# A change to a kernel

A Trainium2 kernel in raw Bass. Each change is traced through the code before it is run; then its result is given, and at the end why.

## The inputs

From the reference program:

~~~python
D_MODEL = 2048
BATCH = 1
SEQ = 256
DEPTH = 1
DEC_BATCH = 8
DEC_SEQ = 4
PAST_LEN = 2048
PAGE_SIZE = 128
D_MIX = D_MODEL
D_CONV = D_MIX // 2
D_POOL = D_MIX - D_CONV
CONV_HEADS = 8
CONV_WIDTH = 31
POOL_WINDOWS = (2, 4, 8, 16)
N_POOL_GROUPS = len(POOL_WINDOWS)
POOL_GROUP_DIM = D_POOL // N_POOL_GROUPS
POOL_MAX_W = max(POOL_WINDOWS)
N_EXPERT_GROUPS = 4
EXPERTS_PER_GROUP = 8
N_EXPERTS = N_EXPERT_GROUPS * EXPERTS_PER_GROUP
TOP_K_IN_GROUP = 2
D_EXPERT = 512
PROJ_COLS = 2 * D_CONV + D_POOL
EPS = 1e-6
kernel_name = "hymba_conv_pool_hiermoe_step"
_drawn_inputs = setup_inputs
def setup_inputs(seed: int = 0) -> dict:
    key = jax.random.key(seed)
    ks = jax.random.split(key, 24)
    f = jnp.float32
    nrm = lambda k, shape, s: jax.random.normal(k, shape, f) * s
    return {
        "x_prompt": nrm(ks[0], (BATCH, SEQ, D_MODEL), 1.0),
        "x_sample": nrm(ks[1], (DEC_BATCH, DEC_SEQ, D_MODEL), 1.0),
        "state_conv": nrm(ks[2], (DEPTH, DEC_BATCH, CONV_WIDTH - 1, D_CONV), 0.5),
        "state_pool": nrm(ks[3], (DEPTH, DEC_BATCH, POOL_MAX_W - 1, D_POOL), 1.0),
        "g_mix": 1.0 + nrm(ks[4], (DEPTH, D_MODEL), 0.02),
        "w_in": nrm(ks[5], (DEPTH, D_MODEL, PROJ_COLS), D_MODEL ** -0.5),
        "w_dw": nrm(ks[6], (DEPTH, CONV_WIDTH, D_CONV), CONV_WIDTH ** -0.5),
        "b_dw": nrm(ks[7], (DEPTH, D_CONV), 0.02),
        "ln_g": 1.0 + nrm(ks[8], (DEPTH, D_CONV), 0.02),
        "ln_b": nrm(ks[9], (DEPTH, D_CONV), 0.02),
        "w_pool": nrm(ks[10], (DEPTH, N_POOL_GROUPS, POOL_GROUP_DIM, POOL_GROUP_DIM), POOL_GROUP_DIM ** -0.5),
        "pool_scale": 1.0 + nrm(ks[11], (DEPTH, D_POOL), 0.1),
        "w_out": nrm(ks[12], (DEPTH, D_MIX, D_MODEL), 0.5 * D_MIX ** -0.5),
        "g_ffn": 1.0 + nrm(ks[13], (DEPTH, D_MODEL), 0.02),
        "w_rg": nrm(ks[14], (DEPTH, D_MODEL, N_EXPERT_GROUPS), D_MODEL ** -0.5),
        "b_rg": nrm(ks[15], (DEPTH, N_EXPERT_GROUPS), 0.01),
        "w_re": nrm(ks[16], (DEPTH, D_MODEL, N_EXPERTS), D_MODEL ** -0.5),
        "b_re": nrm(ks[17], (DEPTH, N_EXPERTS), 0.01),
        "w_gate": nrm(ks[18], (DEPTH, N_EXPERTS, D_MODEL, D_EXPERT), D_MODEL ** -0.5),
        "w_up": nrm(ks[19], (DEPTH, N_EXPERTS, D_MODEL, D_EXPERT), D_MODEL ** -0.5),
        "w_down": nrm(ks[20], (DEPTH, N_EXPERTS, D_EXPERT, D_MODEL), D_EXPERT ** -0.5),
        "g_final": 1.0 + nrm(ks[21], (D_MODEL,), 0.02),
    }
def setup_inputs(seed=0):
    import zlib
    import numpy as np
    out = dict(_drawn_inputs(seed))
    spreads = {}
    factors = {'ln_g': 3.552, 'b_rg': 68.228, 'g_final': 21.127, 'ln_b': 10.268, 'b_re': 6.452}
    for name, (base, spread) in spreads.items():
        noise = np.random.default_rng([zlib.crc32(name.encode()), seed]).standard_normal(out[name].shape)
        drawn = base * np.exp(spread * noise) if base else spread * noise
        out[name] = __import__('jax').numpy.asarray(drawn.astype(out[name].dtype))
    for name, factor in factors.items():
        out[name] = (out[name] * factor).astype(out[name].dtype)
    return out
~~~

## The kernel

This version passes the check below. Parts that the changes do not touch are left out, as marked.

~~~python
import concourse.bass as bass
from concourse import mybir
from contextlib import ExitStack
F32 = mybir.dt.float32
I32 = mybir.dt.int32
ALU = mybir.AluOpType
ACT = mybir.ActivationFunctionType
AXX = mybir.AxisListType.X
P = 128
D = 2048
KT = D // P
SEQ, NSEQ, SLEN = 256, 8, 4
NS = NSEQ * SLEN
NTOK = SEQ + NS
TS = (128, 128, 32)
T0 = (0, 128, 256)
TT = len(TS)
LANDING = (2, 0, 1)
assert sum(TS) == NTOK and T0[2] == SEQ and TS[2] == NS
QC = D // 4
CT = 8
DC = CT * P
W, HC = 31, 30
PERC = 2 * W + 4
HP = 15
AEXT = HC + NTOK
ULINE = HP + SEQ + NSEQ * (HP + SLEN)
SM0 = HP + SEQ
NE, NG, EG = 32, 4, 8
FE = 512
NR = NG + NE
EPS = 1e-6
BIG = 1e30
BLK = 64
CAP = 64
OVP = (2 * NTOK // CAP + 1) // 2
PAIRS = NE // 2
NBLK = 2 * (PAIRS + OVP)
PAD = 4096
AWAKE_START = (7, 4, 2)
AWAKE_SCALE = 8
HISTB = (4, 6, 7, 5, 4, 6)
AWAKE_ROUTE = (18, 4, 2)
SELB = (0, 1, 7, 0)
PARTB = ((0, 1, 6, 7), (4, 5, 2, 3))
GU_WORDS = KT * 2 * FE
WD_WORDS = (FE // P) * D
O_HT = 0
O_UL = O_HT + KT * NTOK
O_HIST = O_UL + CT * ULINE
O_ST = O_HIST + CT * NSEQ * HC
O_PROW = O_ST + CT * NTOK
O_AW = O_PROW + DC
O_HW = O_AW + 2 * AEXT
O_ACC = O_HW + 2 * NSEQ * (HC + SLEN)
O_VW = O_ACC + 2 * NTOK
O_SG = O_VW + 2 * NTOK
assert O_SG + 2 * NTOK <= GU_WORDS and CT * NTOK <= GU_WORDS - O_AW
O_MIX = GU_WORDS
O_WDR = O_MIX + CT * NTOK
O_WS = O_HIST
assert 4 * ULINE <= CT * NSEQ * HC
O_YC = O_MIX + KT * NTOK
O_AK = O_YC + CT * NTOK
AK = HC + NS
UK = HP + NS
O_UK = O_AK + CT * AK
# ... lines 68 to 70 left out
WSLOT = KT * 2 * P
class Chain:
    def __init__(self, engine, sem):
        self.engine, self.sem, self.base, self.n = engine, sem, 0, 0
    def step(self, ins):
        ins.then_inc(self.sem, 1)
        self.n += 1
    def link(self, ins):
        self.step(ins)
        self.engine.wait_ge(self.sem, self.base + self.n)
    def loop(self, i, per):
        self.start, self.per = self.base + self.n, per
        self.base, self.n = self.start + i * per, 0
    def end(self, times):
        assert self.n == self.per, (self.n, self.per)
        self.base, self.n = self.start + times * self.per, 0
def hybrid_decoder_step(nc, x_prompt, x_sample, state_conv, state_pool, g_mix, w_in, w_dw, b_dw, ln_g, ln_b,
# ... lines 88 to 90 left out
    with ctx:
        def sb(name, shape, dt=F32):
            return ctx.enter_context(nc.sbuf_tensor(name, shape, dt))
        def sem(name):
            return ctx.enter_context(nc.semaphore(name))
        yexp_dram = nc.dram_tensor("expert_rows", [NTOK * 4, D // 2], F32).ap()
        arena = sb("arena", [P, GU_WORDS + WD_WORDS])
        stage = sb("stage", [P, 2 * WSLOT])
        x1r = sb("x1r", [P, TT, D])
# ... lines 100 to 103 left out
        ident = sb("ident", [P, P])
        ones = sb("ones", [P, P])
        earlier = sb("earlier", [P, P])
        pv = sb("pv", [64, P])
        pvT = sb("pvT", [P, 64])
# ... lines 109 to 112 left out
        lns = sb("lns", [P, 4 * NTOK])
# ... lines 114 to 169 left out
        eid = sb("eid", [P, 2 * OVP, 1])
        eid_i = sb("eid_i", [P, 2 * OVP + 1], I32)
        ps = [ctx.enter_context(nc.psum_tensor(f"bank{b}", [P, 512], F32)) for b in range(8)]
        def words(t, off, n, parts=P):
            return t[0:parts, off:off + n]
        def dyn(t, off, n, parts=P):
            return t[0:parts, bass.DynSlice(off, n)]
        nmean, lnv, lnr, lnt = (words(lns, a * NTOK, NTOK) for a in range(4))
        ylast = words(lns, 0, D // 2)
        hT = words(arena, O_HT, KT * NTOK).rearrange("p (k t) -> p k t", k=KT)
        uline = words(arena, O_UL, CT * ULINE).rearrange("p (j t) -> p j t", j=CT)
        crow = words(arena, O_ST, 2 * DC, 120).rearrange("p (a c) -> p a c", a=2)
        prow = words(arena, O_PROW, DC, 120)
        prod = words(arena, O_ST, 2 * NS * W).rearrange("p (c t w) -> p c t w", c=2, t=NS)
        sT = words(arena, O_ST, CT * NTOK).rearrange("p (j t) -> p j t", j=CT)
        aw = words(arena, O_AW, 2 * AEXT).rearrange("p (c t) -> p c t", c=2)
        hw = words(arena, O_HW, 2 * NSEQ * (HC + SLEN)).rearrange("p (c s t) -> p c s t", c=2, s=NSEQ)
        acc = words(arena, O_ACC, 2 * NTOK).rearrange("p (c t) -> p c t", c=2)
        vw = words(arena, O_VW, 2 * NTOK).rearrange("p (c t) -> p c t", c=2)
        sg = words(arena, O_SG, 2 * NTOK).rearrange("p (c t) -> p c t", c=2)
        sqw = words(arena, O_AW, CT * NTOK).rearrange("p (j t) -> p j t", j=CT)
        mixT = words(arena, O_MIX, KT * NTOK).rearrange("p (k t) -> p k t", k=KT)
        ws = words(arena, O_WS, 4 * ULINE).rearrange("p (a j t) -> p a j t", a=2, j=2)
        yc = words(arena, O_YC, CT * NTOK).rearrange("p (j t) -> p j t", j=CT)
# ... lines 194 to 200 left out
        wsl = [words(stage, a * WSLOT, WSLOT).rearrange("p (k c) -> p k c", k=KT) for a in range(2)]
        xgT = words(stage, 0, D).rearrange("p (k s) -> p k s", k=KT)
        xTk = xT[:, :].rearrange("p (k t) -> p k t", k=KT)
# ... lines 204 to 212 left out
        diag = words(x1w, 0, TT * P).rearrange("p (t c) -> p t c", t=TT)
# ... lines 214 to 224 left out
        pgm, pgf, pbd, plg, plb, pps = (pvT[:, a:b] for a, b in ((0, 16), (16, 32), (32, 40), (40, 48), (48, 56), (56, 64)))
        x_in = [sem(f"x_in{t}") for t in range(TT)]
        pv_in = sem("pv_in")
        gfp_in = sem("gfp_in")
        wdr_in = sem("wdr_in")
        st_in = sem("st_in")
# ... lines 231 to 234 left out
        slot_in = [sem(f"slot_in{a}") for a in range(2)]
# ... lines 236 to 257 left out
        rest_zero = sem("rest_zero")
# ... lines 259 to 263 left out
        pvT_mm = sem("pvT_mm")
        xT_mm = sem("xT_mm")
        rbc_mm = sem("rbc_mm")
        wdT_mm = sem("wdT_mm")
        hist_mm = sem("hist_mm")
        vg_mm = sem("vg_mm")
# ... lines 270 to 283 left out
        pvT_ready = sem("pvT_ready")
        xT_ready = sem("xT_ready")
        wdT_ready = sem("wdT_ready")
        hist_ready = sem("hist_ready")
        v_evac = sem("v_evac")
# ... lines 289 to 298 left out
        exp_done = sem("exp_done")
        sl_ready = sem("sl_ready")
        aT_ready = sem("aT_ready")
        y0_ready = sem("y0_ready")
        act_chain = sem("act_chain")
        dve_chain = sem("dve_chain")
        conv_chain = sem("conv_chain")
        diag_ready = sem("diag_ready")
        hT_ready = sem("hT_ready")
        glu_ready = sem("glu_ready")
        centred = sem("centred")
        half_sum = sem("half_sum")
        sum_ready = sem("sum_ready")
        half_sq = sem("half_sq")
        var_ready = sem("var_ready")
        yn_ready = sem("yn_ready")
        wrs_ready = sem("wrs_ready")
        x1_ready = [sem("x1_ready0"), sem("x1_ready1")]
        act_in = sem("act_in")
# ... lines 318 to 345 left out
        COL = 2 * P
        @block.sync
        def _(sp):
            sp.dma_start(x1r[0:NS, 2, :], xs_rows).then_inc(x_in[2], 16)
            for t in range(2):
                sp.dma_start(x1r[:, t, :], x_prompt[0, T0[t]:T0[t] + P, :]).then_inc(x_in[t], 16)
            sp.dma_start(wsl[0][:, 0:KT // 2, :], win[:, 0:KT // 2, 0:COL]).then_inc(half_in, 16)
            sp.dma_start(wsl[0][:, KT // 2:KT, :], win[:, KT // 2:KT, 0:COL]).then_inc(slot_in[0], 16)
            sp.dma_start(wsl[1], win[:, :, DC:DC + COL]).then_inc(slot_in[1], 16)
            with sp.Fori(1, 4) as g:
                for a in range(2):
                    sp.wait_ge(vg_mm, 4 * g + 2 * a - 2)
                    sp.dma_start(wsl[a], win[:, :, bass.DynSlice(g * COL + a * DC, COL)]).then_inc(slot_in[a], 16)
            for c in range(4):
                sp.wait_ge(vg_mm if c < 2 else u_mm, 14 + 2 * c if c < 2 else 2 * c - 2)
                sp.dma_start(wsl[c % 2], win[:, :, 2 * DC + (3 - c) * COL:2 * DC + (4 - c) * COL]).then_inc(slot_in[c % 2], 16)
            sp.wait_ge(u_mm, 6)
            sp.dma_start(wsl[0][:, 0:CT, :], wpool).then_inc(slot_in[0], 16)
            def load_gu(e, c, g, s=0):
                k = 2 if s == 1 and c == 0 else 8 * c
                w = (wgate, wup)[g][:, bass.DynSlice(e, 1), k:8 * c + 8, :].rearrange("p o k f -> p (o k f)")
                sp.dma_start(wgu[:, c, g, k - 8 * c:8, :].rearrange("p k f -> p (k f)"), w).then_inc(gu_in[c], 16)
            def load_first(e):
                for g, src in ((0, wgate), (1, wup)):
                    w = src[:, bass.DynSlice(e, 1), 0:2, :].rearrange("p o k f -> p (o k f)")
                    sp.dma_start(wgu_first[:, g, :, :].rearrange("p k f -> p (k f)"), w).then_inc(first_in, 16)
            def load_wd_part(e, s, h, j):
                w = wdown[:, bass.DynSlice(e, 1), h, j, :].rearrange("p o d -> p (o d)")
                sp.dma_start(wdn[s][h][:, j * D:(j + 1) * D], w).then_inc(wd_in[s][h], 16)
            def load_wd(e, s, h):
                w = wdown[:, bass.DynSlice(e, 1), h, :, :].rearrange("p o j d -> p (o j d)")
                sp.dma_start(wdn[s][h], w).then_inc(wd_in[s][h], 16)
            for c in range(8):
# ... lines 379 to 382 left out
                else:
                    sp.wait_ge(o_mm, 2 * c - 2)
                sp.dma_start(wsl[(c + 1) % 2], wout[:, :, c * COL:(c + 1) * COL]).then_inc(slot_in[(c + 1) % 2], 16)
                if c == 1:
                    sp.wait_ge(st_out, 16 * 4)
# ... lines 388 to 406 left out
            def gate_up(e, n, s):
                for c in range(2):
                    sp.wait_ge(gu_used, 4 * n + 2 * c - 2)
                    for g in range(2):
                        load_gu(e, c, g, s)
            def first_gate_up(e, n):
                sp.wait_ge(gu_used, 4 * n - 7)
                load_first(e)
            def down(e, n, s):
                for h in range(2):
                    sp.wait_ge(wd_used, 4 * n + 2 * h - 6)
                    load_wd(e, s, h)
            def next_weights(e):
                gate_up(e, e, 1)
                down(e + 1, e + 1, 0)
                gate_up(e + 1, e + 1, 0)
                first_gate_up(e + 2, e + 2)
# ... lines 424 to 449 left out
            for t in range(2):
                for c in range(2):
                    sp.dma_start(yg[:, t, c, :], by_token[T0[t]:T0[t] + P, c * D:(c + 1) * D]).then_inc(yg_in[t][c], 16)
            sp.wait_ge(gu_used, 4 * NE)
            for c in range(2):
                sp.dma_start(yq[:, c, :], by_token[SEQ:NTOK, c * D:(c + 1) * D].rearrange("t (q d) -> q t d", q=4)).then_inc(yq_in[c], 16)
            sp.wait_ge(yq_in[1], 16)
            sp.dma_start(gfin, g_final[None, :].to_broadcast([P, D])).then_inc(gfin_in, 16)
            sp.dma_start(gfq, g_final.rearrange("(q o d) -> q o d", q=4, o=1).to_broadcast([4, NS, QC])).then_inc(gfin_in, 16)
            sp.wait_ge(out_ready, 1)
            sp.dma_start(y_prompt[0, 0:P, :], yg[:, 0, 0, :]).then_inc(fin_out, 16)
# ... lines 461 to 466 left out
            sp.wait_ge(fin_out, 16 * 4)
        @block.tensor
        def _(pe):
            def stay_awake(n, bank=1):
                for _ in range(n):
                    pe.matmul(ps[bank][:, 0:P], ones[:, :], ones[:, :], start=True, stop=True)
            pe.wait_ge(const_ready, 2)
            for i, t in enumerate(LANDING):
                stay_awake(AWAKE_START[i], 6)
                pe.wait_ge(x_in[t], 16)
                n = TS[t]
                for b in range(4):
                    if i:
                        pe.wait_ge(xT_ready, 4 * (i - 1) + b + 1)
                    for k in range(4 * b, 4 * b + 4):
                        last = pe.transpose(ps[b][:, (k % 4) * n:(k % 4 + 1) * n], x1r[0:n, t, k * P:(k + 1) * P], ident[0:n, 0:n])
                    last.then_inc(xT_mm, 1)
            pe.wait_ge(pv_in, 16 * 6)
            pe.transpose(ps[7][:, 0:64], pv[:, :], ident[0:64, 0:64]).then_inc(pvT_mm, 1)
            stay_awake(AWAKE_SCALE, 6)
            pe.wait_ge(diag_ready, 1)
            for t in range(TT):
                last = pe.matmul(ps[4][:, T0[t]:T0[t] + TS[t]], ones[0:TS[t], :], diag[0:TS[t], t, 0:TS[t]], start=True, stop=True)
            last.then_inc(rbc_mm, 1)
            def taps_and_states():
                pe.wait_ge(wdr_in, 16)
                for j in range(CT):
                    last = pe.transpose(ps[5][:, 32 * j:32 * j + W], wdr[:, j * P:(j + 1) * P], ident[0:W, 0:W])
                last.then_inc(wdT_mm, 1)
                pe.wait_ge(st_in, 16 * 3)
                for b in range(4):
                    if b == 3:
                        pe.wait_ge(wdT_ready, 1)
                    for j in (2 * b, 2 * b + 1):
                        for a in range(2):
                            o = (j % 2) * 240 + a * 120
                            last = pe.transpose(ps[HISTB[b]][:, o:o + 120], crow[:, a, j * P:(j + 1) * P], ident[0:120, 0:120])
                    last.then_inc(hist_mm, 1)
                for b in range(2):
                    pe.wait_ge(hist_ready, b + 1)
                    for j in range(4 * b, 4 * b + 4):
                        o = (j % 4) * 120
                        last = pe.transpose(ps[HISTB[4 + b]][:, o:o + 120], prow[:, j * P:(j + 1) * P], ident[0:120, 0:120])
                    last.then_inc(hist_mm, 1)
            def dense(bank, a, cc, rhs, order=range(KT), late=None, each=None, between=None):
                for n, k in enumerate(order):
                    if each:
                        pe.wait_ge(each, k + 1)
                    if late and n == KT // 2:
                        pe.wait_ge(*late)
                    if between and n == KT // 2:
                        between()
                    last = pe.matmul(ps[bank][:, 0:NTOK], wsl[a][:, k, cc * P:(cc + 1) * P], rhs[:, k, :],
                                     start=(n == 0), stop=(n == KT - 1))
                return last
            pe.wait_ge(half_in, 16)
            for cc in range(2):
                dense(cc, 0, cc, hT, late=(slot_in[0], 16) if cc == 0 else None, each=hT_ready if cc == 0 else None).then_inc(vg_mm, 1)
            taps_and_states()
            pe.wait_ge(slot_in[1], 16)
            for cc in range(2):
                dense(2 + cc, 1, cc, hT).then_inc(vg_mm, 1)
            pe.wait_ge(v_evac, 2)
            with pe.Fori(1, 4) as g:
                for a in range(2):
                    pe.wait_ge(slot_in[a], 16 * g + 16)
                    if a:
                        pe.wait_ge(v_evac, 2 * g + 1)
                    for cc in range(2):
                        dense(2 * a + cc, a, cc, hT).then_inc(vg_mm, 1)
                pe.wait_ge(v_evac, 2 * g + 2)
            def channel_sum(bank, parts):
                for j in range(2):
                    last = pe.matmul(ps[bank][:, 0:NTOK], ones[:, :], parts[:, j, :], start=(j == 0), stop=(j == 1))
                return last
            def pool_inputs(m):
                c, r = m % 2, m // 2
                pe.wait_ge(slot_in[c], 16 * (5 + r))
                if r == 0:
                    pe.wait_ge(v_evac if c == 0 else g_evac, CT)
                else:
                    pe.wait_ge(u_evac[c], 2)
                for cc in range(2):
                    dense(2 * c + cc, c, cc, hT).then_inc(u_mm, 1)
            pool_inputs(0)
            pool_inputs(1)
# ... lines 553 to 566 left out
            for b in range(2):
                for j in range(4 * b, 4 * b + 4):
                    last = pe.transpose(ps[2 + b][0:UK, (j % 4) * P:(j % 4 + 1) * P], uk[:, j, :], ident[:, :])
                last.then_inc(st_mm, 1)
            pe.wait_ge(slot_in[0], 16 * 7)
            pe.wait_ge(nmean_ready, 1)
            pe.wait_ge(var_ready, 1)
# ... lines 574 to 584 left out
            def rows_and_router(o, q):
                pe.wait_ge(x1_ready[q % 2], 2 * o + q // 2 + 1)
                if q == 0:
                    pe.wait_ge(row_evac, TT * o + 1)
                for t in range(TT):
                    last = pe.transpose(ps[2 + t][0:TS[t], q * P:(q + 1) * P], x1wk[:, q, T0[t]:T0[t] + TS[t]], ident[:, :])
                last.then_inc(row_mm, 1)
                for t in range(TT):
                    pe.matmul(ps[5 + t][0:TS[t], 0:NR], x1wk[:, q, T0[t]:T0[t] + TS[t]], dyn(wr, (4 * o + q) * NR, NR),
                              start=False, stop=False)
            def projection(o, first=False, last=False):
                for q in range(4):
                    a = 1 - q // 2
                    if q % 2 == 0:
                        pe.wait_ge(slot_in[a], 16 * o + (16 * 7 if a else 16 * 8))
                    if first and q == 0:
                        dense(q % 2, a, q % 2, mixT, order=pooled_first, late=(mix_ready, CT)).then_inc(o_mm, 1)
                    elif last and q == 3:
                        dense(q % 2, a, q % 2, mixT, between=lambda: rows_and_router(3, 2)).then_inc(o_mm, 1)
                        break
                    else:
                        dense(q % 2, a, q % 2, mixT).then_inc(o_mm, 1)
                    if q:
                        rows_and_router(o, q - 1)
# ... lines 609 to 639 left out
            pe.wait_ge(row_evac, 4 * TT + 1)
            pe.wait_ge(rest_zero, 2)
            def select(m, b):
                if b == 0:
                    pe.wait_ge(hot_ready, m + 1)
                if b == 3:
                    pe.wait_ge(xgT_ready, 4 * m + 1)
                for k in range(4 * b, 4 * b + 4):
                    for t in range(TT):
                        last = pe.matmul(ps[SELB[b]][:, (k % 4) * P:(k % 4 + 1) * P], x1r[:, t, k * P:(k + 1) * P], hot[:, t, :],
                                         start=(t == 0), stop=(t == TT - 1))
                last.then_inc(xgT_mm, 1)
            def pair(i, first=False, ahead=True, last=False):
                for s in range(2):
                    n = 2 * i + s
# ... lines 655 to 685 left out
                    def down(q, m):
                        half, j = q // 2, q % 2
                        for h in range(2):
                            mm = pe.matmul(ps[2 + m][BLK * h:BLK * (h + 1), :],
                                           aT[:, j * P + BLK * half:j * P + BLK * (half + 1)],
                                           wdn[s][half][:, j * D + 1024 * h + 512 * m:j * D + 1024 * h + 512 * (m + 1)],
                                           start=(q == 0), stop=(q == 3))
                        return mm
# ... lines 694 to 728 left out
            for t in range(2):
# ... lines 730 to 733 left out
                for m in range(2):
# ... lines 735 to 738 left out
                    for h in range(2):
                        pe.matmul(ps[PARTB[t][2 * m + h]][:, :], lastT[BLK * h:BLK * (h + 1), T0[t]:T0[t] + P],
                                  ylast[BLK * h:BLK * (h + 1), 512 * m:512 * (m + 1)], start=(t == 0), stop=True).then_inc(part_mm, 1)
            pe.wait_ge(yq_in[1], 16)
            pe.wait_ge(part_added, 1)
# ... lines 744 to 749 left out
            pe.wait_ge(part_added, 2)
            pe.matmul(ps[1][:, 0:TT], same_token[:, :], ssb[:, :], start=True, stop=True).then_inc(total_mm, 1)
        @block.scalar
        def _(act):
            vecs = ((g_mix, 0, 16), (g_ffn, 16, 32), (b_dw, 32, 40), (ln_g, 40, 48), (ln_b, 48, 56), (pool_scale, 56, 64))
            for v, a, b in vecs:
                act.dma_start(pv[a:b, :], v[0].rearrange("(j p) -> j p", p=P)).then_inc(pv_in, 16)
            act.wait_ge(const_ready, 2)
            act.activation(ssp[:, 0:1], ones[:, 0:1], ACT.Sqrt)
            for i, t in enumerate(LANDING):
                for b in range(4):
                    act.wait_ge(xT_mm, 4 * i + b + 1)
                    act.copy(xTk[:, 4 * b:4 * b + 4, T0[t]:T0[t] + TS[t]],
                             ps[b][:, 0:4 * TS[t]].rearrange("p (k t) -> p k t", k=4)).then_inc(xT_ready, 1)
            act.wait_ge(act_in, 1)
            act.activation(sq[:, :], va[:, :], ACT.Sqrt).then_inc(sqrt_done, 1)
            act.wait_ge(pvT_mm, 1)
            act.copy(pvT[:, :], ps[7][:, 0:64]).then_inc(pvT_ready, 1)
            def values(g):
                for cc in range(2):
                    act.wait_ge(vg_mm, 4 * g + cc + 1)
                    act.copy(vw[:, cc, :], ps[cc][:, 0:NTOK]).then_inc(v_evac, 1)
            def gates(g):
                for cc in range(2):
                    act.wait_ge(vg_mm, 4 * g + cc + 3)
                    act.activation(sg[:, cc, :], ps[2 + cc][:, 0:NTOK], ACT.Sigmoid).then_inc(g_evac, 1)
                act.wait_ge(glu_ready, 2 * g + 2)
            values(0)
            act.wait_ge(wdT_mm, 1)
            act.copy(wdT3[:, :, 0:W], ps[5][:, 0:256].rearrange("p (j w) -> p j w", j=CT)[:, :, 0:W]).then_inc(wdT_ready, 1)
            act.wait_ge(pvT_ready, 1)
            act.copy(wdT3[:, :, W:32].rearrange("p j o -> p (j o)"), pbd).then_inc(wdT_ready, 1)
            for b in range(4):
                act.wait_ge(hist_mm, b + 1)
                act.copy(words(arena, O_HIST + 480 * b, 480), ps[HISTB[b]][:, 0:480]).then_inc(hist_ready, 1)
            for b in range(2):
                act.wait_ge(hist_mm, 5 + b)
# ... lines 787 to 794 left out
            def pool_line(n):
                c, j = n % 4, CT - 2 - 2 * (n // 2) + n % 2
                act.wait_ge(u_mm, n + 1)
                act.copy(uline[:, j, HP:SM0], ps[c][:, 0:SEQ])
                act.copy(uk[:, j, :], ps[c][:, SEQ - HP:NTOK])
                act.copy(uline[:, j, SM0:ULINE].rearrange("p (s t) -> p s t", s=NSEQ)[:, :, HP:HP + SLEN],
                         ps[c][:, SEQ:NTOK].rearrange("p (s t) -> p s t", s=NSEQ)).then_inc(u_evac[c // 2], 1)
# ... lines 802 to 805 left out
            act.wait_ge(centred, 1)
            act.activation(words(arena, O_AW, CT * NTOK), words(arena, O_YC, CT * NTOK), ACT.Square).then_inc(squared, 1)
            pool_line(6)
            pool_line(7)
# ... lines 810 to 819 left out
            for n, (b, r) in enumerate(((6, AK), (7, AK), (2, UK), (3, UK))):
                act.wait_ge(st_mm, n + 1)
                act.copy(strow[0:r, n // 2, (n % 2) * 512:(n % 2 + 1) * 512], ps[b][0:r, :]).then_inc(st_ready, 1)
            act.wait_ge(st_ready, 4)
            act.dma_start(conv_p[0, 0], strow[0:HC, 0, :]).then_inc(st_out, 16)
# ... lines 825 to 828 left out
            def row_squares(o, q0, q1, col):
                act.wait_ge(row_mm, 4 * o + q1)
                for t in range(TT):
                    act.activation(ysb[0:TS[t], t % 2, (t // 2) * 512 + q0 * P:(t // 2) * 512 + q1 * P], ps[2 + t][0:TS[t], q0 * P:q1 * P], ACT.Square,
                                   accum_out=dyn(ssp, 5 * t + col, 1, TS[t])).then_inc(act_chain, 1)
            with act.Fori(0, 3) as o:
                row_squares(o, 0, 4, o)
# ... lines 836 to 839 left out
            for t in range(TT):
                act.copy(x1p[0:TS[t], t, 96:128, :], ps[2 + t][0:TS[t], :].rearrange("r (p k) -> r p k", k=KT)).then_inc(row_evac, 1)
            act.wait_ge(act_in, 3)
            act.activation(r4b[:, :, :], r4[:, :, :], ACT.Exp).then_inc(exp_done, 1)
# ... lines 844 to 846 left out
            for q in range(4):
                act.copy(x1q[NS * q:NS * (q + 1), :].rearrange("r (p k) -> r p k", k=KT), x1p[0:NS, 2, 32 * q:32 * (q + 1), :]).then_inc(x1q_ready, 1)
            def pair(i, first=False, last=False):
                for s in range(2):
# ... lines 851 to 855 left out
                    act.wait_ge(at_mm, n + 1)
                    act.copy(aT[:, :], ps[6][:, 0:256]).then_inc(aT_ready, 1)
                    if first and s == 0:
                        act.wait_ge(dst_ready, 2)
# ... lines 860 to 874 left out
            with act.If(n_over > 0):
                with act.Fori(0, OVP) as j:
                    pair(PAIRS + j)
            act.activation(preload[:, :], ones[:, 0:1], ACT.Sqrt).then_inc(act_over, 1)
            act.copy(x1n.rearrange("r (p k) -> r p k", k=KT), x1p[:, 1, :, :]).then_inc(x1n_ready, 1)
            def root(n, a, b):
                act.wait_ge(act_in, 5 + n)
                act.activation(sq[:, a:b], va[:, a:b], ACT.Sqrt).then_inc(sqrt_done, 1)
            for t in range(2):
                for c, to in ((0, ss), (1, ssp)):
                    act.wait_ge(part_added, 4 * t + 4 if c else 4 * t + 3)
                    act.activation(yg[:, t, 1, c * (D // 2):(c + 1) * (D // 2)], yg[:, t, 0, c * (D // 2):(c + 1) * (D // 2)],
                                   ACT.Square, accum_out=to[:, t:t + 1]).then_inc(act_chain, 1)
# ... lines 888 to 893 left out
        def _(dve):
            ch = Chain(dve, dve_chain)
            link = ch.link
            def rsqrt(v, root, r, tmp, n):
                dve.wait_ge(sqrt_done, n)
                link(dve.reciprocal(r, root))
                link(dve.tensor_tensor(tmp, r, r, ALU.mult))
                link(dve.scalar_tensor_tensor(out=tmp, in0=tmp, scalar=-0.5, in1=v, op0=ALU.mult, op1=ALU.mult))
                link(dve.scalar_tensor_tensor(out=r, in0=tmp, scalar=1.5, in1=r, op0=ALU.add, op1=ALU.mult))
            for a, b in ((NS, 2 * NS), (2 * NS, P)):
                dve.memset(x1r[a:b, 2, :], 0.0).then_inc(rest_zero, 1)
            link(dve.memset(ss[:, :], 0.0))
            for t in LANDING:
                dve.wait_ge(x_in[t], 16)
                n = TS[t]
                link(dve.tensor_tensor_reduce(out=words(arena, O_MIX, D, n), in0=x1r[0:n, t, 0:D], in1=x1r[0:n, t, 0:D],
                                              scale=1.0, scalar=0.0, op0=ALU.mult, op1=ALU.add, accum_out=ss[0:n, t:t + 1]))
            dve.tensor_scalar(va[:, :], ss[:, :], 1.0 / D, EPS, ALU.mult, ALU.add).then_inc(act_in, 1)
            dve.wait_ge(act_in, 1)
            rsqrt(va[:, :], sq[:, :], rs[:, :], tn[:, :], 1)
            dve.wait_ge(const_ready, 1)
            for t in range(TT):
                last = dve.tensor_scalar(diag[0:TS[t], t, 0:TS[t]], ident[0:TS[t], 0:TS[t]], rs[0:TS[t], t:t + 1], None, ALU.mult)
            last.then_inc(diag_ready, 1)
            dve.wait_ge(pvT_ready, 1)
            dve.wait_ge(rbc_mm, 1)
            for k in range(KT):
                if k % 4 == 0:
                    dve.wait_ge(xT_ready, 4 * (TT - 1) + k // 4 + 1)
                dve.scalar_tensor_tensor(out=hT[:, k, :], in0=xTk[:, k, :], scalar=pgm[:, k:k + 1], in1=ps[4][:, 0:NTOK],
                                         op0=ALU.mult, op1=ALU.mult).then_inc(hT_ready, 1)
            with dve.Fori(0, 4) as g:
                for cc in range(2):
                    dve.wait_ge(g_evac, 2 * g + cc + 1)
                    dve.tensor_tensor(aw[:, cc, HC:AEXT], vw[:, cc, :], sg[:, cc, :], ALU.mult).then_inc(glu_ready, 1)
                dve.wait_ge(glu_ready, 2 * g + 2)
                dve.wait_ge(work_ready, g + 1)
                for w in range(W):
                    for cc in range(2):
                        src, dst = aw[:, cc, w:w + SEQ], acc[:, cc, 0:SEQ]
                        fin = dyn(arena, O_YC + (2 * g + cc) * NTOK, SEQ)
                        if w == 0:
                            ins = dve.tensor_scalar(dst, src, wdw[:, cc, 0:1], wdw[:, cc, W:W + 1], ALU.mult, ALU.add)
                        else:
                            dve.wait_ge(conv_chain, PERC * g + 2 * w + cc - 1)
                            ins = dve.scalar_tensor_tensor(out=(fin if w == W - 1 else dst), in0=src, scalar=wdw[:, cc, w:w + 1],
                                                           in1=dst, op0=ALU.mult, op1=ALU.add)
                        ins.then_inc(conv_chain, 1)
# ... lines 942 to 971 left out
            def residual(o):
                for q in range(4):
                    dve.wait_ge(o_mm, 4 * o + q + 1)
                    dve.tensor_tensor(x1wk[:, q, :], ps[q % 2][:, 0:NTOK], dyn(xT, (4 * o + q) * NTOK, NTOK),
                                      ALU.add).then_inc(x1_ready[q % 2], 1)
            def rows(o):
                for t in range(TT):
                    dve.wait_ge(act_chain, TT * o + t + 1)
                    dve.tensor_copy(x1p[0:TS[t], t, bass.DynSlice(32 * o, 32), :],
                                    ps[2 + t][0:TS[t], :].rearrange("r (p k) -> r p k", k=KT)).then_inc(row_evac, 1)
            with dve.Fori(0, 3) as o:
                residual(o)
# ... lines 984 to 997 left out
            def over(a, n):
                return a.to_broadcast([P, TT, n])
# ... lines 1000 to 1004 left out
            iota32 = iof[:, None, 0:NE].to_broadcast([P, TT, NE])
            def first(onehot, values, top, tmp, n, iota, mark=ALU.is_equal):
                link(dve.tensor_tensor(tmp, values, over(top, n), ALU.is_equal))
                link(dve.scalar_tensor_tensor(out=tmp, in0=tmp, scalar=-64.0, in1=iota, op0=ALU.mult, op1=ALU.add))
                link(dve.tensor_reduce(ix[:, :, :], tmp, AXX, ALU.min))
                link(dve.scalar_tensor_tensor(out=onehot, in0=iota, scalar=-64.0, in1=over(ix[:, :, :], n), op0=ALU.add, op1=mark))
# ... lines 1011 to 1027 left out
            def one_hot(m):
                dve.tensor_scalar(slot[:, :, :], slot[:, :, :], float(-P), None, ALU.add).then_inc(key_ready, 1)
                dve.wait_ge(key_ready, m)
                for c, dst in ((0, hot0), (1, hot)):
                    dve.tensor_tensor(dst, slots, slot[:, c, :][:, :, None].to_broadcast([P, TT, P]), ALU.is_equal).then_inc(hot_chain, 1)
                dve.wait_ge(hot_chain, 3 * m - 1)
                dve.tensor_tensor(hot, hot, hot0, ALU.add).then_inc(hot_chain, 1)
                dve.wait_ge(hot_chain, 3 * m)
                dve.tensor_tensor(hot, hot, rs[:, :, None].to_broadcast([P, TT, P]), ALU.mult).then_inc(hot_ready, 1)
            def inputs(m, b):
                dve.wait_ge(xgT_mm, 4 * m + b + 1)
                dve.tensor_tensor(xgT[:, 4 * b:4 * b + 4, :], ps[SELB[b]][:, :].rearrange("p (k s) -> p k s", k=4),
                                  gfp[:, 4 * b:4 * b + 4, None].to_broadcast([P, 4, P]), ALU.mult).then_inc(xgT_ready, 1)
# ... lines 1041 to 1043 left out
            def take(v):
                ch.step(dve.tensor_tensor(rc[:, :, :], v, oh1[:, :, :], ALU.mult))
                link(dve.tensor_tensor(rc2[:, :, :], v, oh2[:, :, :], ALU.mult))
                ch.step(dve.tensor_reduce(slot[:, 0, :], rc[:, :, :], AXX, ALU.add))
                link(dve.tensor_reduce(slot[:, 1, :], rc2[:, :, :], AXX, ALU.add))
# ... lines 1049 to 1105 left out
            def rest_of_routing():
                link(dve.tensor_tensor(ecmp[:, :, :], incl[:, None, :].to_broadcast([P, 2 * OVP, NE]),
                                       iof[:, 0:2 * OVP, None].to_broadcast([P, 2 * OVP, NE]), ALU.is_le))
                link(dve.tensor_reduce(eid[:, :, :], ecmp[:, :, :], AXX, ALU.add))
                ch.step(dve.tensor_scalar(eid_i[:, 0:2 * OVP], eid[:, :, :].rearrange("p j o -> p (j o)"), float(NE - 1), None, ALU.min))
                dve.wait_ge(dve_chain, ch.n)
                dve.tensor_copy(eid_i[:, 2 * OVP:2 * OVP + 1], incl[:, NE - 1:NE]).then_inc(over_ready, 1)
                link(dve.tensor_scalar(io_i[:, :], io_i[:, :], NS - 1, None, ALU.bitwise_and))
                dve.tensor_scalar(same_token[:, :], io_i[:, :], 0.0, None, ALU.is_equal).then_inc(token_ready, 1)
                link(dve.memset(ssb[:, :], 0.0))
            def add_part(t):
                dve.wait_ge(first_sum, t + 1)
                for m in range(2):
                    for h in range(2):
                        n = 4 * t + 2 * m + h
                        seg = yg[:, t, 0, 1024 * h + 512 * m:1024 * h + 512 * (m + 1)]
                        dve.wait_ge(part_mm, n + 1)
                        dve.tensor_tensor(seg, seg, ps[PARTB[t][2 * m + h]][:, :], ALU.add).then_inc(part_added, 1)
            def mean_square(t):
                dve.wait_ge(act_chain, 5 * TT + 2 * t + 2)
                link(dve.tensor_tensor(va[:, t:t + 1], ss[:, t:t + 1], ssp[:, t:t + 1], ALU.add))
                return dve.tensor_scalar(va[:, t:t + 1], va[:, t:t + 1], 1.0 / D, EPS, ALU.mult, ALU.add)
            def inverse_root(n, a, b):
                dve.wait_ge(act_in, 5 + n)
                rsqrt(va[:, a:b], sq[:, a:b], rs[:, a:b], tn[:, a:b], 4 + n)
            def gain(t, d0, d1):
                dve.scalar_tensor_tensor(out=yg[:, t, 0, d0:d1], in0=yg[:, t, 0, d0:d1], scalar=rs[:, t:t + 1], in1=gfin[:, d0:d1],
                                         op0=ALU.mult, op1=ALU.mult).then_inc(out_ready, 1)
            def last_one_hot():
                link(dve.tensor_scalar(key[:, :, :], slot[:, :, :], float(BLK), None, ALU.add))
                for c in range(2):
                    link(dve.tensor_tensor(last_hot[c][:, :, 0:BLK], iof[:, None, 0:BLK].to_broadcast([P, TT, BLK]),
                                           key[:, c, :][:, :, None].to_broadcast([P, TT, BLK]), ALU.is_equal))
                link(dve.tensor_tensor(last_hot[0][:, :, 0:BLK], last_hot[0][:, :, 0:BLK], last_hot[1][:, :, 0:BLK], ALU.add))
                dve.tensor_copy(last_hot[0][:, :, BLK:P], last_hot[0][:, :, 0:BLK]).then_inc(last_ready, 1)
                link(dve.memset(lastP, 0.0))
            def pair(i, first=False, ahead=True, last=False):
                for s in range(2):
                    n = 2 * i + s
# ... lines 1145 to 1211 left out
        def _(pool):
# ... lines 1213 to 1219 left out
            link(pool.memset(lg[:, :, :], 0.0))
            pool.memset(ones[:, :], 1.0).then_inc(const_ready, 1)
            link(pool.memset(aw[:, :, 0:HC], 0.0))
            link(pool.memset(uline[:, :, 0:HP], 0.0))
# ... lines 1224 to 1238 left out
            pool.sem_inc(const_ready, 1)
            pool.wait_ge(slot_in[0], 16)
            pool.dma_start(wdr, w_dw[0]).then_inc(wdr_in, 16)
            srow = state_conv[0].rearrange("s t c -> (s t) c")
            for a in range(2):
                pool.dma_start(crow[:, a, :], srow[120 * a:120 * (a + 1), :]).then_inc(st_in, 16)
            pool.dma_start(prow, state_pool[0].rearrange("s t c -> (s t) c")).then_inc(st_in, 16)
            pool.wait_ge(slot_in[1], 16)
            pool.dma_start(wr3[:, :, 0:NG], w_rg[0].rearrange("(k p) c -> p k c", p=P)).then_inc(wr_in, 16)
            pool.dma_start(wr3[:, :, NG:NR], w_re[0].rearrange("(k p) c -> p k c", p=P)).then_inc(wr_in, 16)
# ... lines 1249 to 1294 left out
            def scatter_rows(rows, at, done):
                pool.indirect_dma_start(out=yexp_dram, out_offset=bass.IndirectOffsetOnAxis(ap=at, axis=0),
                                        in_=rows, in_offset=None, bounds_check=4 * NTOK - 1, oob_is_err=False).then_inc(done, 16)
            def scatter(i, last=False, over=False):
                for s in range(2):
# ... lines 1300 to 1304 left out
                    if not (isinstance(i, int) and i == 0):
                        pool.wait_ge(y_out[s], 16 * i - 16 * (s if over else 0))
                    pool.sem_inc(ysb_free[s], 1)
                    if isinstance(i, int) and i == 0:
# ... lines 1309 to 1328 left out
_INS = ["x_prompt", "x_sample", "state_conv", "state_pool", "g_mix", "w_in", "w_dw", "b_dw", "ln_g", "ln_b", "w_pool",
        "pool_scale", "w_out", "g_ffn", "w_rg", "b_rg", "w_re", "b_re", "w_gate", "w_up", "w_down", "g_final"]
_OUTS = [(1, SEQ, D), (NSEQ, SLEN, D), (1, 1, HC, DC), (1, NSEQ, HC, DC), (1, 1, HP, DC), (1, NSEQ, HP, DC)]
def kernel(**inputs):
# ... lines 1333 to 1338 left out
    for name in _INS:
        a = _np.ascontiguousarray(inputs[name])
        arrays[f"in_{name}_dram"] = a
        args.append(nc.dram_tensor(f"in_{name}_dram", a.shape, _mybir.dt.from_np(a.dtype), kind="ExternalInput").ap())
    for i, shape in enumerate(_OUTS):
        args.append(nc.dram_tensor(f"out_{i}_dram", shape, _mybir.dt.float32, kind="ExternalOutput").ap())
# ... lines 1345 to 1348 left out
~~~

## The check

Each version is built for the chip and then run in the instruction-level simulator with its race detector on. The run must end, and the outputs must be finite and agree with the reference within bounds. A version can fail by a data race, a semaphore race, a deadlock, NaN or inf, wrong values, a read of memory that it has not written, or a refusal by the build. The simulator fills memory that was never written with NaN and refuses most reads of bytes that still belong to an earlier tile.

## Change 1, to the kernel above

~~~diff
--- before.py
+++ after.py
@@ -176,6 +176,8 @@
             return t[0:parts, bass.DynSlice(off, n)]
         nmean, lnv, lnr, lnt = (words(lns, a * NTOK, NTOK) for a in range(4))
         ylast = words(lns, 0, D // 2)
+        xg = [words(arena, o, CT * NTOK).rearrange("p (k t) -> p k t", k=CT) for o in (O_MIX, O_YC)]
+        rbc = words(lns, 0, NTOK)
         hT = words(arena, O_HT, KT * NTOK).rearrange("p (k t) -> p k t", k=KT)
         uline = words(arena, O_UL, CT * ULINE).rearrange("p (j t) -> p j t", j=CT)
         crow = words(arena, O_ST, 2 * DC, 120).rearrange("p (a c) -> p a c", a=2)
@@ -305,6 +307,8 @@
         conv_chain = sem("conv_chain")
         diag_ready = sem("diag_ready")
         hT_ready = sem("hT_ready")
+        xg_ready = sem("xg_ready")
+        rbc_ready = sem("rbc_ready")
         glu_ready = sem("glu_ready")
         centred = sem("centred")
         half_sum = sem("half_sum")
@@ -473,6 +477,9 @@
             pe.wait_ge(const_ready, 2)
             for i, t in enumerate(LANDING):
                 stay_awake(AWAKE_START[i], 6)
+                if i == TT - 1:
+                    pe.wait_ge(pv_in, 16 * 6)
+                    pe.transpose(ps[7][:, 0:64], pv[:, :], ident[0:64, 0:64]).then_inc(pvT_mm, 1)
                 pe.wait_ge(x_in[t], 16)
                 n = TS[t]
                 for b in range(4):
@@ -481,13 +488,24 @@
                     for k in range(4 * b, 4 * b + 4):
                         last = pe.transpose(ps[b][:, (k % 4) * n:(k % 4 + 1) * n], x1r[0:n, t, k * P:(k + 1) * P], ident[0:n, 0:n])
                     last.then_inc(xT_mm, 1)
-            pe.wait_ge(pv_in, 16 * 6)
-            pe.transpose(ps[7][:, 0:64], pv[:, :], ident[0:64, 0:64]).then_inc(pvT_mm, 1)
-            stay_awake(AWAKE_SCALE, 6)
-            pe.wait_ge(diag_ready, 1)
-            for t in range(TT):
-                last = pe.matmul(ps[4][:, T0[t]:T0[t] + TS[t]], ones[0:TS[t], :], diag[0:TS[t], t, 0:TS[t]], start=True, stop=True)
-            last.then_inc(rbc_mm, 1)
+            def scale_rows():
+                pe.wait_ge(diag_ready, 1)
+                for t in range(TT):
+                    last = pe.matmul(ps[4][:, T0[t]:T0[t] + TS[t]], ones[0:TS[t], :], diag[0:TS[t], t, 0:TS[t]], start=True, stop=True)
+                last.then_inc(rbc_mm, 1)
+            def values_unscaled(cc, between):
+                if cc == 0:
+                    stay_awake(AWAKE_SCALE, 6)
+                for k in range(KT):
+                    if cc == 0:
+                        pe.wait_ge(xg_ready, k + 1)
+                        if k == KT // 2:
+                            pe.wait_ge(slot_in[0], 16)
+                    if between and k == KT // 2:
+                        between()
+                    last = pe.matmul(ps[cc][:, 0:NTOK], wsl[0][:, k, cc * P:(cc + 1) * P], xg[k // CT][:, k % CT, :],
+                                     start=(k == 0), stop=(k == KT - 1))
+                return last
             def taps_and_states():
                 pe.wait_ge(wdr_in, 16)
                 for j in range(CT):
@@ -521,11 +539,11 @@
                 return last
             pe.wait_ge(half_in, 16)
             for cc in range(2):
-                dense(cc, 0, cc, hT, late=(slot_in[0], 16) if cc == 0 else None, each=hT_ready if cc == 0 else None).then_inc(vg_mm, 1)
+                values_unscaled(cc, scale_rows if cc else None).then_inc(vg_mm, 1)
             taps_and_states()
             pe.wait_ge(slot_in[1], 16)
             for cc in range(2):
-                dense(2 + cc, 1, cc, hT).then_inc(vg_mm, 1)
+                dense(2 + cc, 1, cc, hT, each=hT_ready if cc == 0 else None).then_inc(vg_mm, 1)
             pe.wait_ge(v_evac, 2)
             with pe.Fori(1, 4) as g:
                 for a in range(2):
@@ -757,14 +775,17 @@
             act.wait_ge(const_ready, 2)
             act.activation(ssp[:, 0:1], ones[:, 0:1], ACT.Sqrt)
             for i, t in enumerate(LANDING):
+                if i == TT - 1:
+                    act.wait_ge(pvT_mm, 1)
+                    act.copy(pvT[:, :], ps[7][:, 0:64]).then_inc(pvT_ready, 1)
                 for b in range(4):
                     act.wait_ge(xT_mm, 4 * i + b + 1)
                     act.copy(xTk[:, 4 * b:4 * b + 4, T0[t]:T0[t] + TS[t]],
                              ps[b][:, 0:4 * TS[t]].rearrange("p (k t) -> p k t", k=4)).then_inc(xT_ready, 1)
             act.wait_ge(act_in, 1)
             act.activation(sq[:, :], va[:, :], ACT.Sqrt).then_inc(sqrt_done, 1)
-            act.wait_ge(pvT_mm, 1)
-            act.copy(pvT[:, :], ps[7][:, 0:64]).then_inc(pvT_ready, 1)
+            act.wait_ge(rbc_mm, 1)
+            act.copy(rbc, ps[4][:, 0:NTOK]).then_inc(rbc_ready, 1)
             def values(g):
                 for cc in range(2):
                     act.wait_ge(vg_mm, 4 * g + cc + 1)
@@ -774,7 +795,6 @@
                     act.wait_ge(vg_mm, 4 * g + cc + 3)
                     act.activation(sg[:, cc, :], ps[2 + cc][:, 0:NTOK], ACT.Sigmoid).then_inc(g_evac, 1)
                 act.wait_ge(glu_ready, 2 * g + 2)
-            values(0)
             act.wait_ge(wdT_mm, 1)
             act.copy(wdT3[:, :, 0:W], ps[5][:, 0:256].rearrange("p (j w) -> p j w", j=CT)[:, :, 0:W]).then_inc(wdT_ready, 1)
             act.wait_ge(pvT_ready, 1)
@@ -900,14 +920,20 @@
                 link(dve.tensor_tensor(tmp, r, r, ALU.mult))
                 link(dve.scalar_tensor_tensor(out=tmp, in0=tmp, scalar=-0.5, in1=v, op0=ALU.mult, op1=ALU.mult))
                 link(dve.scalar_tensor_tensor(out=r, in0=tmp, scalar=1.5, in1=r, op0=ALU.add, op1=ALU.mult))
-            for a, b in ((NS, 2 * NS), (2 * NS, P)):
-                dve.memset(x1r[a:b, 2, :], 0.0).then_inc(rest_zero, 1)
             link(dve.memset(ss[:, :], 0.0))
-            for t in LANDING:
+            def square_sum(t):
                 dve.wait_ge(x_in[t], 16)
                 n = TS[t]
-                link(dve.tensor_tensor_reduce(out=words(arena, O_MIX, D, n), in0=x1r[0:n, t, 0:D], in1=x1r[0:n, t, 0:D],
+                link(dve.tensor_tensor_reduce(out=words(arena, O_HW, D, n), in0=x1r[0:n, t, 0:D], in1=x1r[0:n, t, 0:D],
                                               scale=1.0, scalar=0.0, op0=ALU.mult, op1=ALU.add, accum_out=ss[0:n, t:t + 1]))
+            for t in LANDING[:-1]:
+                square_sum(t)
+            dve.wait_ge(pvT_ready, 1)
+            for k in range(KT):
+                if k % 4 == 0:
+                    dve.wait_ge(xT_ready, 4 * (TT - 1) + k // 4 + 1)
+                dve.tensor_scalar(xg[k // CT][:, k % CT, :], xTk[:, k, :], pgm[:, k:k + 1], None, ALU.mult).then_inc(xg_ready, 1)
+            square_sum(LANDING[-1])
             dve.tensor_scalar(va[:, :], ss[:, :], 1.0 / D, EPS, ALU.mult, ALU.add).then_inc(act_in, 1)
             dve.wait_ge(act_in, 1)
             rsqrt(va[:, :], sq[:, :], rs[:, :], tn[:, :], 1)
@@ -915,16 +941,19 @@
             for t in range(TT):
                 last = dve.tensor_scalar(diag[0:TS[t], t, 0:TS[t]], ident[0:TS[t], 0:TS[t]], rs[0:TS[t], t:t + 1], None, ALU.mult)
             last.then_inc(diag_ready, 1)
-            dve.wait_ge(pvT_ready, 1)
-            dve.wait_ge(rbc_mm, 1)
+            dve.wait_ge(rbc_ready, 1)
+            dve.wait_ge(xg_ready, KT)
             for k in range(KT):
-                if k % 4 == 0:
-                    dve.wait_ge(xT_ready, 4 * (TT - 1) + k // 4 + 1)
-                dve.scalar_tensor_tensor(out=hT[:, k, :], in0=xTk[:, k, :], scalar=pgm[:, k:k + 1], in1=ps[4][:, 0:NTOK],
-                                         op0=ALU.mult, op1=ALU.mult).then_inc(hT_ready, 1)
+                dve.tensor_tensor(hT[:, k, :], xg[k // CT][:, k % CT, :], rbc, ALU.mult).then_inc(hT_ready, 1)
+            for cc in range(2):
+                dve.wait_ge(vg_mm, cc + 1)
+                dve.tensor_tensor(vw[:, cc, :], ps[cc][:, 0:NTOK], rbc, ALU.mult).then_inc(v_evac, 1)
+            for a, b in ((NS, 2 * NS), (2 * NS, P)):
+                dve.memset(x1r[a:b, 2, :], 0.0).then_inc(rest_zero, 1)
             with dve.Fori(0, 4) as g:
                 for cc in range(2):
                     dve.wait_ge(g_evac, 2 * g + cc + 1)
+                    dve.wait_ge(v_evac, 2 * g + cc + 1)
                     dve.tensor_tensor(aw[:, cc, HC:AEXT], vw[:, cc, :], sg[:, cc, :], ALU.mult).then_inc(glu_ready, 1)
                 dve.wait_ge(glu_ready, 2 * g + 2)
                 dve.wait_ge(work_ready, g + 1)
~~~

### Trace

1. The hunks in order.
- New views: `xg` at arena `O_MIX` and `O_YC`, and `rbc` at the first 288 words of `lns`.
- New semaphores: `xg_ready`, `rbc_ready`.
- PE: the `pv` transpose into bank 7 moves before the third landing. The scale matmuls into bank 4 become `scale_rows`, called halfway through the second values matmul. `values_unscaled` reads `xg` into banks 0 and 1, and the first gate matmul now waits on `hT_ready`.
- ACT: the `pvT` copy moves earlier, a copy of bank 4 into `rbc` is added, and `values(0)` is removed.
- DVE: scratch moves to `O_HW`, `xg` is produced before the last square sum, `hT` becomes `xg` times `rbc`, DVE writes the first `vw`, the `x1r` memsets move later, and a `v_evac` wait is added.

2. Arena offsets in words: `O_HT` 0, `O_UL` 4608, `O_HIST` 7992, `O_ST` 9912, `O_PROW` 12216, `O_AW` 13240, `O_HW` 13876, `O_ACC` 14420, `O_VW` 14996, `O_SG` 15572, `O_MIX` 16384, `O_WDR` 18688, `O_YC` 20992, `O_AK` 23296. So `xg[0]` covers 16384 to 18688 and `xg[1]` covers 20992 to 23296. `wdr` (1024 words from 18688) and `ak` (from 23296) lie outside both.

3. Does the new scratch hit anything? It covers 13876 to 15924, that is `hw`, `acc`, `vw` and part of `sg`. Pool's `memset(aw[:, :, 0:HC], 0.0)` ends below 13876, and `prow` ends at 13240. ACT writes `sg` after `vg_mm` 3, which needs `hT_ready`, which DVE raises after its linked square sums. History data reaches `hw` only after the `hist_mm` transposes, which follow PE's `diag_ready` wait. The printed lines show no overlap in time; some Pool lines are left out.

4. The `pvT` move. At i=2 PE waits `pv_in` 96, transposes, and signals. ACT copies landing 1 through `xT_ready` 8, then waits `pvT_mm` 1. PE's b=0 of landing 2 waits `xT_ready` 5, which ACT supplies before that wait. There is no cycle. Bank 7 is next written by the history transposes at b=2; by then PE has passed `xg_ready` 16, and DVE reached that after `pvT_ready`. Bank 7 is ordered.

5. `xg` production: k=0 waits `xT_ready` 9, k=8 waits 11, k=15 waits 12. ACT raises these in order, and the Trainium skill's PSUM page states that the ScalarE queue is strict FIFO. Bank 0 is free for the first values matmul, since `xg_ready` 1 implies that the last bank 0 copy has finished; `xg_ready` 16 covers bank 1. The operands are SBUF plus a [P,1] scalar, legal for VectorE.

6. Reuse of `xg[1]` as `yc`: the conv loop writes `yc` at w=30. DVE has by then waited `vg_mm` 2, so both PE readers are done, and DVE's own `hT` reads precede `hT_ready`, which leads through the gates to `g_evac`. The overwrite comes after every read.

7. `vw` and `v_evac`: DVE gives 1 and 2. ACT's `values(1)` starts after `gates(0)`, which waits `glu_ready` 2, so the old `vw` has been read. In trip g=1 DVE waits `v_evac` 3 and 4, and in g=3 it waits 7 and 8. The totals agree with PE's `2 * g + 1` and `2 * g + 2`. Only DVE can meet the first pair.

8. A cycle among PE, ACT and DVE? PE in cc=1 at k=8 waits `diag_ready`. DVE needs `sqrt_done`, and ACT supplies that after its transposed copies, before its `rbc_mm` wait. PE then raises `rbc_mm`, ACT copies, and DVE builds `hT`, which PE needs only at the gates. Everything advances.

9. Bank 4. Who now reads it, and who writes it next? The read is ACT's `act.copy(rbc, ps[4][:, 0:NTOK]).then_inc(rbc_ready, 1)`, started by `rbc_mm` 1. The next write is in `taps_and_states`: `HISTB` is (4, 6, 7, 5, 4, 6), so b=0 transposes `crow` into `ps[4]`, columns 0 to 480, covering the 288 columns being read.

10. Does a wait close that? PE's waits between `rbc_mm` and that transpose are `wdr_in` 16 and `st_in` 48; the guard `if b == 3: pe.wait_ge(wdT_ready, 1)` comes only for the fourth group. `wdr_in` and `st_in` count DMAs that Pool issues behind `const_ready` and `slot_in[0]`. `rbc_ready` is awaited only by DVE, and what DVE raises from it, `hT_ready`, is awaited by PE only in the gate matmul after `taps_and_states`. Before the change, the reader of bank 4 was DVE's `hT` product, and the first values matmul carried `each=hT_ready`, so PE passed `hT_ready` 16 before touching bank 4 again. That guard moved behind the write.

11. Could time or queue order still settle it? After `rbc_mm`, PE runs eight more matmuls of cc=1 and the tap transposes, so the copy usually ends first, but that is only duration. The engines have separate instruction streams, and the PSUM page says that two engines on one bank and quadrant at once are not arbitrated, so a semaphore must guard them. PE's own in-order matmuls say nothing about ACT. The later history groups do not help either: `hist_ready` 1 follows the ACT copy, but it is awaited only after the four `crow` groups.

12. Remaining places. `rbc` shares words with `nmean`, whose statistics follow the conv, long after the last `rbc` read at `v_evac` 2. The `x1r` memsets touch rows 32 to 127 of slice 2, outside the rows DVE and PE read early, and PE's `rest_zero` 2 wait stands. The `link` count is still one memset plus three sums.

13. Forecast: the one fault found is bank 4, where ACT's read for `rbc` and PE's first history transpose have no ordering. No cycle, space problem or wrong count was found. The race detector should report a PSUM data race between the two, whatever the run's timing.

Verdict before the run: it fails with a data race (chance of passing: 4 in 100).

### Result

The version failed with a data race.

~~~text
PsumBankConflict: PSUM bank conflict (core 0): PE WRITE(bank4) and the earlier Activation READ(bank4) both use PSUM bank 4, partitions 0-31, and nothing orders them: the earlier instruction is Activation instruction #22 and engine PE is only synchronized with Activation instructions through #21.
Prior Instruction I-2169 : ACT TensorCopy wait:S[rbc_mm]>=1 out=[dt.float32@lns_set:[[1152, 128], [1, 288]]] in=[dt.float32@bank4_set:[[512, 128], [1, 288]]]  update:S[rbc_ready]++1
Current Instruction I-555 :  PE Matmult wait:S[st_in]>=48 out=[dt.float32@bank4_set:[[512, 128], [1, 120]]] in=[dt.float32@ident_set:[[128, 120], [1, 120]], dt.float32@arena_set+9912:[[24576, 120], [1, 128]]] start_tensor_calc=True stop_tensor_calc=True is_transpose=True tile_size=(128, 128) tile_position=(0, 0) 
~~~

## Trying a fix

Steps 9 to 11 found this fault. Activation instruction #22 is the copy into `rbc` that waits `rbc_mm` 1; PE is synchronized only through #21, and its `st_in` 48 wait precedes the b=0 `crow` transpose into bank 4. PE needs `rbc_ready` 1 before that write.

~~~diff
--- before.py
+++ after.py
@@ -513,4 +513,5 @@
                 last.then_inc(wdT_mm, 1)
                 pe.wait_ge(st_in, 16 * 3)
+                pe.wait_ge(rbc_ready, 1)
                 for b in range(4):
                     if b == 3:
~~~

The new wait puts the history transpose into bank 4 after the ACT read. ACT needs only `rbc_mm` 1, which PE raises earlier, so no cycle arises, and `rbc_ready` reaches exactly 1. Banks 5, 6 and 7 already have ordering. The remaining risk is a second fault hidden behind this one, likely in left-out Pool lines that touch `hw` or the state tiles. Chance of passing: 87 in 100.

The patched version passed the check.

The run confirms that one `rbc_ready` wait orders the transpose into bank 4 after the copy; the patched version was not run on a chip. The patch cures the fault and keeps the whole change. It gives up only an overlap of the state transposes with that copy. The second fault that the forecast feared, a guess at left-out Pool lines, did not show. The printed code shows no other place to mend.

## Why change 1 failed

The deciding rule is on the Trainium skill's PSUM page: two engines must not use one bank and quadrant unguarded. In the kernel before the change, DVE read bank 4, and the first values matmul waited on `hT_ready` up to 16, so PE passed those reads before the state transposes. An overlap on a chip raises `PSUM_COLLISION` and can corrupt the read. Whether this copy overlaps the transpose there was not run.

The trace in hindsight. The forecast was right. Steps 9 and 10 decided it: they listed the two DMA waits and showed that `hT_ready` had moved behind the write.

One detail is false. Step 5 says "k=15 waits 12"; the guard `if k % 4 == 0` puts the wait for 12 at k=12, and k=15 issues none. The ordering claim stands.

Recounted and correct: the arena offsets, the 480 columns, the eight matmuls after `rbc_mm`, and the `v_evac` values.

Step 11's "usually ends first" is a guess at timing, not run. Step 3 leans partly on left-out Pool lines. The patched version keeps the new scratch, `xg`, `rbc` and `v_evac` lines, and the check raises nothing against them.

To carry over. When a PSUM bank's reader moves to another engine, or a wait that guarded the bank moves later, find the bank's next write and check that some wait before it follows the new read; a wait on a DMA semaphore does not order it unless that DMA was issued after the read was known complete.
